# A change to a kernel

A Trainium2 kernel in raw Bass. Each change is traced through the code before it is run; then its result is given, and at the end why.

## The inputs

From the reference program:

~~~python
D_MODEL = 1024
BATCH = 1
SEQ = 512
DEPTH = 1
DIFF_HEADS = 4
DIFF_QK_DIM = 64
DIFF_V_DIM = 2 * DIFF_QK_DIM
DIFF_WIDTH = DIFF_HEADS * DIFF_V_DIM
MOBA_HEADS = 8
MOBA_HEAD_DIM = 64
MOBA_WIDTH = MOBA_HEADS * MOBA_HEAD_DIM
MOBA_BLOCK = 256
MOBA_TOPK = 3
MOBA_Q_CHUNK = 16
MIX_WIDTH = DIFF_WIDTH + MOBA_WIDTH
IN_WIDTH = 4 * DIFF_WIDTH + 4 * MOBA_WIDTH
N_BUCKETS = 32
MAX_DISTANCE = 128
N_BIAS_HEADS = DIFF_HEADS + MOBA_HEADS
Q_BLOCK = 128
NORM_EPS = 1e-6
SUBLN_EPS = 1e-5
NEG = -1e30
kernel_name = "hymba_diff_moba_hybrid"
_drawn_inputs = setup_inputs
def setup_inputs(seed: int = 0) -> dict:
    key = jax.random.key(seed)
    ks = jax.random.split(key, 8)
    x = jax.random.normal(ks[0], (BATCH, SEQ, D_MODEL), jnp.float32)
    norm_pre_g = 1.0 + 0.02 * jax.random.normal(ks[1], (DEPTH, D_MODEL), jnp.float32)
    w_in = jax.random.normal(ks[2], (DEPTH, D_MODEL, IN_WIDTH), jnp.float32) * D_MODEL ** -0.5
    diff_lambda = 0.1 * jax.random.normal(ks[3], (DEPTH, 4, DIFF_QK_DIM), jnp.float32)
    diff_subln_g = 1.0 + 0.02 * jax.random.normal(ks[4], (DEPTH, DIFF_V_DIM), jnp.float32)
    w_out = jax.random.normal(ks[5], (DEPTH, MIX_WIDTH, D_MODEL), jnp.float32) * MIX_WIDTH ** -0.5
    norm_post_g = 1.0 + 0.02 * jax.random.normal(ks[6], (DEPTH, D_MODEL), jnp.float32)
    rel_bias = 0.2 * jax.random.normal(ks[7], (N_BUCKETS, N_BIAS_HEADS), jnp.float32)
    return {"x": x, "norm_pre_g": norm_pre_g, "w_in": w_in, "diff_lambda": diff_lambda,
            "diff_subln_g": diff_subln_g, "w_out": w_out, "norm_post_g": norm_post_g,
            "rel_bias": rel_bias}
def setup_inputs(seed=0):
    import zlib
    import numpy as np
    out = dict(_drawn_inputs(seed))
    spreads = {}
    factors = {'diff_lambda': 8.0, 'diff_subln_g': 4.119, 'norm_post_g': 3.88}
    for name, (base, spread) in spreads.items():
        noise = np.random.default_rng([zlib.crc32(name.encode()), seed]).standard_normal(out[name].shape)
        drawn = base * np.exp(spread * noise) if base else spread * noise
        out[name] = __import__('jax').numpy.asarray(drawn.astype(out[name].dtype))
    for name, factor in factors.items():
        out[name] = (out[name] * factor).astype(out[name].dtype)
    return out
~~~

## The kernel

This version passes the check below.

~~~python
import math
from contextlib import ExitStack
import concourse.bass as bass
from concourse import mybir
def bass_hymba_diff_moba_layer(
    nc: bass.Bass,
    x: bass.AP,
    norm_pre_g: bass.AP,
    w_in: bass.AP,
    diff_lambda: bass.AP,
    diff_subln_g: bass.AP,
    w_out: bass.AP,
    norm_post_g: bass.AP,
    rel_bias: bass.AP,
    out: bass.AP,
):
    fp32 = mybir.dt.float32
    fp16 = mybir.dt.float16
    ALU = mybir.AluOpType
    ACT = mybir.ActivationFunctionType
    P = 128
    SEQ, DM = x.shape[1], x.shape[2]
    TILES = SEQ // P
    KT = DM // P
    WIDTH = SEQ
    DH = 64
    CHUNKS = WIDTH // P
    DIFF_HEADS = 4
    HEADS = rel_bias.shape[1]
    BUCKETS = rel_bias.shape[0]
    MAX_DISTANCE = 128
    NORM_EPS, SUBLN_EPS = 1e-6, 1e-5
    LAMBDA_INIT = 0.8 - 0.6 * math.exp(-0.3 * 0)
    MASKED = -3e38
    W_SCALE = 64.0
    Q_SCALE = DH ** -0.5 / W_SCALE
    U_SCALE = 1.0 / W_SCALE
    ROOT_MEAN = DM ** -0.5
    GATE_SCALE = 2.0 * W_SCALE
    D = WIDTH
    GROUPS = [("v", 0, 2 * D), ("q", 0, 0), ("k", 0, D), ("q", 1, 4 * D), ("k", 1, 5 * D), ("v", 1, 6 * D),
              ("g", 1, 7 * D), ("g", 0, 3 * D)]
    GROUP = {(kind, region): g for g, (kind, region, _) in enumerate(GROUPS)}
    IN_UNITS = len(GROUPS) * TILES
    Y_UNITS = 2 * TILES
    UNITS = IN_UNITS + Y_UNITS
    QUARTERS = 4 * (len(GROUPS) + 2)
    FIRST = [("v", 0, t) for t in range(TILES)] + [("q", 0, 0), ("q", 0, 1), ("k", 0, 0)]
    ORDER = FIRST + [("k", 0, 1), ("q", 0, 2), ("q", 0, 3), ("k", 0, 2), ("k", 0, 3)]
    ORDER += [(kind, 1, c) for half in ((0, 1), (2, 3)) for kind in "qk" for c in half]
    ORDER += [(kind, r, t) for kind, r in (("v", 1), ("g", 1), ("g", 0)) for t in range(TILES)]
    ORDER += [("y", half, t) for t in range(TILES) for half in range(2)]
    UNIT = {name: u for u, name in enumerate(ORDER)}
    FIRST_UNITS = len(FIRST)
    def unit_of(u):
        kind, region, i = ORDER[u]
        return kind, region, i, len(GROUPS) + region if kind == "y" else GROUP[kind, region]
    LAST_OF_GROUP = [max(u for u in range(UNITS) if unit_of(u)[3] == g) for g in range(len(GROUPS) + 2)]
    STEPS = [(0, t, c) for c in range(CHUNKS) for t in (3, 0, 2, 1)]
    STEPS += [(1, t, c) for t in range(TILES) for c in range(CHUNKS)]
    NSTEP = len(STEPS)
    SLOTS = NSTEP + 2
    HALF = NSTEP // 2
    MORE = [j for j in range(HALF) if j % 2 == 0] + [20, 22] + list(range(24, 32))
    shares = [(2, 2) if j in MORE else (2, 1) for j in range(SLOTS)]
    quarters = iter((u, q) for u in range(FIRST_UNITS, UNITS) for q in range(4))
    FILL = [tuple([next(quarters) for _ in range(n)] for n in share) for share in shares]
    FILL_END = [[u for part in FILL[j] for u, q in part if q == 3] for j in range(SLOTS)]
    WARM_UP = (8, 2, 8)
    XRES_SLOT = {29 + t: t for t in range(TILES)}
    STORE_SLOT = {32: 0, 33: 1}
    LAST_UNIT = UNITS - 1
    FILL_LAST = [uq for uq in quarters if uq[0] < LAST_UNIT]
    FILL_LAST.sort(key=lambda uq: (uq[0] == LAST_UNIT - 1) * (1 + uq[1] // 2))
    HALF_COLS = [slice(0, WIDTH // 2), slice(WIDTH // 2, WIDTH)]
    LAST_UNITS = [u for u, q in FILL_LAST if q == 3]
    SPLIT_AT_UNIT = [[4], [5, 6], [7, 8], [9, 10], [11], [12], [13]]
    SPLIT_SLOTS = [0, 1] + list(range(4, 12)) + list(range(13, 29))
    SPLIT_IN_SLOT = [[14 + n for n, slot in enumerate(SPLIT_SLOTS) if slot == j] for j in range(SLOTS)]
    TURN_ORDER = [(t, half) for t in range(TILES) for half in range(2)]
    TURN_SLOT = {26: [(0, 0), (0, 1)], 27: [(1, 0), (1, 1)], 31: [(2, 0), (2, 1)], 33: [(3, 0)]}
    POST_SLOT = {(r, n): r * HALF + 4 * n + 5 for r in range(2) for n in range(4)}
    X_PARTS = [2] + [1] * (TILES - 1)
    def x_count(t, part=0):
        return sum(X_PARTS[:t]) + part + 1
    def place(i):
        r, t, c = STEPS[i]
        return c * TILES + t if r == 0 else i
    def p_blocks(i):
        r, t, _ = STEPS[i]
        return (1 + r) * (t + 1)
    x_v = x[0].rearrange("(t p) d -> t p d", p=P)
    out_v = out[0].rearrange("(t p) d -> t p d", p=P)
    w_in_v = w_in[0].rearrange("(k p) n -> p k n", p=P)
    w_out_v = w_out[0].rearrange("(k p) n -> p k n", p=P)
    ROW = SEQ + P
    bias_rows = nc.dram_tensor("bias_rows", (HEADS, ROW), fp32, kind="Internal")
    def strip_view(lo, hi):
        return bass.AP(tensor=bias_rows, offset=lo * ROW, ap=[[1, P], [ROW, hi - lo], [1, SEQ]])
    def first_distance(b):
        exact = BUCKETS // 2
        if b <= exact:
            return b
        return next(n for n in range(exact, SEQ + 1)
                    if n == SEQ or min(exact + int(math.log(n / exact) / math.log(MAX_DISTANCE / exact)
                                                   * (BUCKETS - exact)), BUCKETS - 1) >= b)
    ctx = ExitStack()
    with ctx:
        def sb(name, shape, dt=fp32):
            return ctx.enter_context(nc.sbuf_tensor(name, shape, dt))
        def sem(name):
            return ctx.enter_context(nc.semaphore(name))
        arena = sb("arena", [P, 4 * DM])
        x_sb = arena[:, :].rearrange("p (t d) -> p t d", t=TILES)
        probs = arena[:, 0:2 * DM].rearrange("p (b m n) -> p b m n", b=2, m=2)
        p_halves = arena[:, 2 * DM:4 * DM].bitcast(fp16).rearrange("p (b n) -> p b n", b=2)
        area = sb("area", [P, 4 * DM])
        ht = area[:, :].bitcast(fp16).rearrange("p (h k s) -> p h k s", h=2, k=KT)
        y_sb = area[:, 2 * DM:4 * DM].rearrange("p (b d) -> p b d", b=2)
        stage = sb("stage", [P, 4, 2 * WIDTH])
        w_hi = sb("w_hi", [P, 3, KT, WIDTH], fp16)
        w_lo = sb("w_lo", [P, 3, KT, WIDTH], fp16)
        q_hi = sb("q_hi", [P, 2 * CHUNKS, SEQ], fp16)
        q_lo = sb("q_lo", [P, 2 * CHUNKS, SEQ], fp16)
        k_hi = sb("k_hi", [P, 2 * CHUNKS, SEQ], fp16)
        k_lo = sb("k_lo", [P, 2 * CHUNKS, SEQ], fp16)
        at = [q[:, 0:CHUNKS, :].rearrange("p c (e s) -> p (c e) s", s=P) for q in (q_hi, q_lo)]
        a_halves = [k_hi[:, 2 * b:2 * b + 2, :].rearrange("p c s -> p (c s)") for b in range(2)]
        v_hi = sb("v_hi", [P, TILES, 2 * WIDTH], fp16)
        v_lo = sb("v_lo", [P, TILES, 2 * WIDTH], fp16)
        gates = sb("gates", [P, 2, TILES, WIDTH])
        strips = sb("strips", [P, HEADS, SEQ])
        pt = sb("pt", [P, 2, 4 * TILES, P], fp16)
        g_row = sb("g_row", [P, DM])
        g_rows = g_row[0:KT, 0:P]
        g_cols = sb("g_cols", [P, KT])
        subln = sb("subln", [P, 2 * DH])
        tanh_sb = strips[:, 0:2, :]
        heads_out = sb("heads_out", [P, WIDTH])
        junk = sb("junk", [P, DM], fp16)
        ident = sb("ident", [P, P])
        negmax = sb("negmax", [P, NSTEP, 2])
        sums = sb("sums", [P, NSTEP, 2])
        rsums = sb("rsums", [P, NSTEP, 2])
        ratio = sb("ratio", [P, HALF])
        lam_in = sb("lam_in", [P, 4, DH])
        lam_dot = sb("lam_dot", [P, 2])
        lam_exp = sb("lam_exp", [P, 2])
        neglam = sb("neglam", [P, 1])
        minus_half = sb("minus_half", [P, 4])
        x_sq = sb("x_sq", [P, TILES])
        x_half_sq = sb("x_half_sq", [P, 1])
        x_ms = sb("x_ms", [P, TILES])
        x_rstd = sb("x_rstd", [P, TILES])
        sub_sq = sb("sub_sq", [P, DIFF_HEADS, TILES])
        sub_ms = sb("sub_ms", [P, DIFF_HEADS, TILES])
        sub_rstd = sb("sub_rstd", [P, DIFF_HEADS, TILES])
        y_sq = sb("y_sq", [P, TILES, 3])
        y_most = sb("y_most", [P, 1])
        y_part = sb("y_part", [P, TILES])
        y_ms = sb("y_ms", [P, TILES])
        y_rstd = sb("y_rstd", [P, TILES])
        bias_area = gates[0:HEADS, 0, :, :].rearrange("p t n -> p (t n)")
        row_sb = bias_area[:, 0:ROW]
        rel_t = bias_area[:, ROW:ROW + BUCKETS]
        unit_ps = ctx.enter_context(nc.psum_tensor("unit_ps", [P, 2, 512], fp32))
        score_ps = ctx.enter_context(nc.psum_tensor("score_ps", [P, 4, 512], fp32))
        o_ps = ctx.enter_context(nc.psum_tensor("o_ps", [P, 2, 512], fp32))
        def x_part(t, part):
            n = KT // X_PARTS[t]
            bank = 2 * (t % 2) + part
            banks = score_ps[:, bank:bank + 2 // X_PARTS[t], :]
            return (ht[:, :, part * n:(part + 1) * n, t * P:(t + 1) * P],
                    banks.rearrange("p b (k s) -> p (b k) s", s=P))
        x_loaded = [sem(f"x_loaded{t}") for t in range(TILES)]
        gpre_loaded = sem("gpre_loaded")
        g_turned = sem("g_turned")
        g_scaled = sem("g_scaled")
        gpost_loaded = sem("gpost_loaded")
        small_loaded = sem("small_loaded")
        rel_loaded = sem("rel_loaded")
        rows_stored = sem("rows_stored")
        strips_loaded = [sem(f"strips_loaded{r}") for r in range(2)]
        w_loaded = [sem(f"w_loaded{i}") for i in range(4)]
        xres_loaded = [sem(f"xres_loaded{t}") for t in range(TILES)]
        stored = [sem(f"stored{i}") for i in range(2)]
        stored_last = sem("stored_last")
        split_hi = sem("split_hi")
        split_lo = sem("split_lo")
        consts_ready = sem("consts_ready")
        ident_zero = sem("ident_zero")
        x_squared = sem("x_squared")
        x_half_squared = sem("x_half_squared")
        x_mean = sem("x_mean")
        x_rstd_ready = sem("x_rstd_ready")
        xs_ready = sem("xs_ready")
        ht_hi_ready = sem("ht_hi_ready")
        ht_ready = sem("ht_ready")
        unit_done = sem("unit_done")
        unit_read = sem("unit_read")
        unit_freed = sem("unit_freed")
        row_built = sem("row_built")
        row_masked = sem("row_masked")
        lam_dots = sem("lam_dots")
        lam_exps = sem("lam_exps")
        lam_ready = sem("lam_ready")
        score_ready = sem("score_ready")
        logits_ready = sem("logits_ready")
        exp_done = sem("exp_done")
        rsum_ready = sem("rsum_ready")
        ratio_ready = sem("ratio_ready")
        combined = sem("combined")
        xt_ready = sem("xt_ready")
        p_hi_ready = sem("p_hi_ready")
        p_split = sem("p_split")
        p_turned = [sem(f"p_turned{i}") for i in range(2)]
        values_done = sem("values_done")
        o_freed = sem("o_freed")
        sub_squared = sem("sub_squared")
        sub_mean = sem("sub_mean")
        sub_rstd_ready = sem("sub_rstd_ready")
        sub_scaled = sem("sub_scaled")
        gate_silu = sem("gate_silu")
        diff_gated = sem("diff_gated")
        gated = sem("gated")
        a_hi_ready = sem("a_hi_ready")
        a_split = sem("a_split")
        a_turned = [sem(f"a_turned{i}") for i in range(2)]
        y_weighted = sem("y_weighted")
        y_squared = sem("y_squared")
        y_part_ready = sem("y_part_ready")
        y_most_ready = sem("y_most_ready")
        last_half_done = [sem(f"last_half_done{i}") for i in range(2)]
        y_mean = sem("y_mean")
        y_rstd_ready = sem("y_rstd_ready")
        y_ready = sem("y_ready")
        diff_normed = sem("diff_normed")
        block = ctx.enter_context(nc.Block())
        @block.sync
        def _(sp):
            def load_quarter(n):
                if n >= 4:
                    sp.wait_ge(split_lo, n - 3)
                g, k = n // 4, 2 * (n % 4)
                if g < len(GROUPS):
                    col = GROUPS[g][2]
                    src = w_in_v[:, k:k + 2, col:col + WIDTH]
                else:
                    col = (g - len(GROUPS)) * WIDTH
                    src = w_out_v[:, k:k + 2, col:col + WIDTH]
                sp.dma_start(stage[:, n % 4, :].rearrange("p (k n) -> p k n", k=2), src)\
                    .then_inc(w_loaded[n % 4], 16)
            def turn_probs(i):
                n = p_blocks(i)
                if i >= 2:
                    sp.wait_ge(values_done, i - 1)
                sp.wait_ge(p_split, i + 1)
                sp.dma_start_transpose(pt[:, i % 2, 0:2 * n, :], p_halves[:, i % 2, 0:2 * n * P])\
                    .then_inc(p_turned[i % 2], 16)
            def turn_a(t, half):
                n = TURN_ORDER.index((t, half))
                if t >= 2:
                    sp.wait_ge(unit_done, UNIT["y", 1, t - 2] + 1)
                sp.wait_ge(a_split, n + 1)
                sp.dma_start_transpose(at[t % 2][:, 8 * half:8 * half + 8, :], a_halves[half])\
                    .then_inc(a_turned[half], 16)
            def store_rows(t):
                sp.wait_ge(y_ready, t + 1)
                sp.dma_start(out_v[t], y_sb[:, t % 2, :]).then_inc(stored[t % 2], 16)
            def load_x(t):
                sp.dma_start(x_sb[:, t, :], x_v[t]).then_inc(x_loaded[t], 16)
            load_x(0)
            sp.dma_start(g_rows[:, :], norm_pre_g[0].rearrange("(k p) -> k p", p=P)).then_inc(gpre_loaded, 16)
            load_quarter(0)
            load_quarter(1)
            load_x(1)
            load_quarter(2)
            load_quarter(3)
            load_x(2)
            load_x(3)
            with nc.allow_non_contiguous_dma(reason="32 x 12 table, transposed once"):
                sp.dma_start(rel_t, rel_bias.rearrange("b h -> h b")).then_inc(rel_loaded, 16)
            sp.dma_start(lam_in[:, :, :], diff_lambda[0].partition_broadcast(P)).then_inc(small_loaded, 16)
            sp.dma_start(subln[:, :], diff_subln_g[0].partition_broadcast(P)).then_inc(small_loaded, 16)
            for n in range(4, 9):
                load_quarter(n)
            sp.wait_ge(row_built, 1)
            sp.dma_start(bias_rows.ap(), row_sb).then_inc(rows_stored, 16)
            sp.wait_ge(rows_stored, 16)
            sp.dma_start(strips[:, 0:DIFF_HEADS, :], strip_view(0, DIFF_HEADS)).then_inc(strips_loaded[0], 16)
            for u in range(1, FIRST_UNITS):
                for n in SPLIT_AT_UNIT[u]:
                    load_quarter(n + 4)
            sp.dma_start(strips[:, DIFF_HEADS:HEADS, :], strip_view(DIFF_HEADS, HEADS)).then_inc(strips_loaded[1], 16)
            sp.wait_ge(g_turned, 1)
            sp.dma_start(g_row[:, :], norm_post_g[0].partition_broadcast(P)).then_inc(gpost_loaded, 16)
            for j in range(SLOTS):
                if 1 <= j <= NSTEP:
                    turn_probs(j - 1)
                for t, half in TURN_SLOT.get(j, []):
                    turn_a(t, half)
                for n in SPLIT_IN_SLOT[j]:
                    if n + 4 < QUARTERS:
                        load_quarter(n + 4)
                if j in XRES_SLOT:
                    t = XRES_SLOT[j]
                    sp.wait_ge(split_lo, QUARTERS)
                    sp.dma_start(stage[:, t, :], x_v[t]).then_inc(xres_loaded[t], 16)
                if j in STORE_SLOT:
                    store_rows(STORE_SLOT[j])
            turn_a(TILES - 1, 1)
            store_rows(TILES - 2)
            for half in range(2):
                cols = slice(half * WIDTH, (half + 1) * WIDTH)
                sp.wait_ge(y_ready, TILES + half)
                sp.dma_start(out_v[TILES - 1][:, cols], y_sb[:, (TILES - 1) % 2, cols]).then_inc(stored_last, 16)
            sp.wait_ge(stored[0], 16 * 2)
            sp.wait_ge(stored[1], 16)
            sp.wait_ge(stored_last, 16 * 2)
        @block.gpsimd
        def _(pool):
            nc.gpsimd.memset(ident[:, :], 0.0).then_inc(ident_zero, 1)
            nc.gpsimd.memset(minus_half[:, :], -0.5).then_inc(consts_ready, 1)
            pool.wait_ge(ident_zero, 1)
            nc.gpsimd.affine_select(out=ident[:, :], in_=ident[:, :], compare_op=ALU.not_equal, fill=1.0,
                                    base=0, pattern=[[-1, P]], channel_multiplier=1).then_inc(consts_ready, 1)
            pool.wait_ge(consts_ready, 2)
            for t in range(TILES):
                pool.wait_ge(x_squared, t + 1)
                if t == 0:
                    pool.wait_ge(x_half_squared, 1)
                    nc.gpsimd.tensor_tensor(x_ms[:, 0:1], x_sq[:, 0:1], x_half_sq[:, :], ALU.add)\
                        .then_inc(x_mean, 1)
                else:
                    nc.gpsimd.tensor_scalar(x_ms[:, t:t + 1], x_sq[:, t:t + 1], NORM_EPS, 1.0,
                                            ALU.add, ALU.mult).then_inc(x_mean, 1)
                pool.wait_ge(x_mean, t + 1)
                nc.gpsimd.tensor_tensor(x_rstd[:, t:t + 1], x_ms[:, t:t + 1], minus_half[:, 0:1],
                                        ALU.pow).then_inc(x_rstd_ready, 1)
            nc.gpsimd.memset(row_sb[:, 0:P - 1], MASKED).then_inc(row_masked, 1)
            pool.wait_ge(rel_loaded, 16)
            for b in range(BUCKETS):
                lo = first_distance(b)
                hi = first_distance(b + 1) if b + 1 < BUCKETS else SEQ + 1
                last = nc.gpsimd.tensor_copy(row_sb[:, P - 1 + lo:P - 1 + hi],
                                             rel_t[:, b:b + 1].to_broadcast([HEADS, hi - lo]))
                if b == BUCKETS - 1:
                    last.then_inc(row_built, 1)
            pool.wait_ge(small_loaded, 32)
            keep = (1.0 - LAMBDA_INIT) ** 2
            for c in range(DIFF_HEADS):
                pool.wait_ge(sub_squared, TILES * (c + 1))
                nc.gpsimd.tensor_scalar(sub_ms[:, c, :], sub_sq[:, c, :], 1.0 / (2 * DH * keep),
                                        SUBLN_EPS / keep, ALU.mult, ALU.add).then_inc(sub_mean, 1)
                pool.wait_ge(sub_mean, c + 1)
                nc.gpsimd.tensor_tensor(sub_rstd[:, c, :], sub_ms[:, c, :], minus_half[:, :],
                                        ALU.pow).then_inc(sub_rstd_ready, 1)
                pool.wait_ge(sub_rstd_ready, c + 1)
                rows = gates[:, 0, :, c * P:(c + 1) * P]
                nc.gpsimd.tensor_tensor(rows, rows, sub_rstd[:, c, :].unsqueeze(2).to_broadcast([P, TILES, P]),
                                        ALU.mult).then_inc(sub_scaled, 1)
                pool.wait_ge(sub_scaled, c + 1)
                nc.gpsimd.tensor_tensor(rows, rows, subln[:, :].unsqueeze(1).to_broadcast([P, TILES, P]),
                                        ALU.mult).then_inc(diff_normed, 1)
            for t in range(TILES):
                i = t
                pool.wait_ge(y_squared, 2 * i + 1)
                nc.gpsimd.tensor_scalar(y_part[:, t:t + 1], y_sq[:, t, 0:1], NORM_EPS * W_SCALE ** 2, 1.0,
                                        ALU.add, ALU.mult).then_inc(y_part_ready, 1)
                pool.wait_ge(y_part_ready, i + 1)
                pool.wait_ge(y_squared, 2 * (i + 1))
                if t < TILES - 1:
                    nc.gpsimd.tensor_tensor(y_ms[:, t:t + 1], y_sq[:, t, 1:2], y_part[:, t:t + 1],
                                            ALU.add).then_inc(y_mean, 1)
                else:
                    nc.gpsimd.tensor_tensor(y_most[:, :], y_sq[:, t, 1:2], y_part[:, t:t + 1],
                                            ALU.add).then_inc(y_most_ready, 1)
                    pool.wait_ge(y_most_ready, 1)
                    pool.wait_ge(y_squared, Y_UNITS + 1)
                    nc.gpsimd.tensor_tensor(y_ms[:, t:t + 1], y_sq[:, t, 2:3], y_most[:, :],
                                            ALU.add).then_inc(y_mean, 1)
                pool.wait_ge(y_mean, i + 1)
                nc.gpsimd.tensor_tensor(y_rstd[:, t:t + 1], y_ms[:, t:t + 1], minus_half[:, 0:1],
                                        ALU.pow).then_inc(y_rstd_ready, 1)
        @block.tensor
        def _(pe):
            def x_transposes(t, part=0):
                pe.wait_ge(xs_ready, x_count(t, part))
                if t >= 2:
                    pe.wait_ge(ht_ready, x_count(t - 2, X_PARTS[t - 2] - 1))
                n = KT // X_PARTS[t]
                for k in range(part * n, (part + 1) * n):
                    last = nc.tensor.transpose(score_ps[:, 2 * (t % 2) + k // 4, (k % 4) * P:(k % 4 + 1) * P],
                                               x_sb[:, t, k * P:(k + 1) * P], ident[:, :])
                last.then_inc(xt_ready, 1)
            def warm_up(n):
                for _ in range(n):
                    nc.tensor.matmul(unit_ps[:, 1, 0:P], ident[:, :], ident[:, :], start=True, stop=True)
            def unit_quarter(u, q):
                kind, half, i, g = unit_of(u)
                bank = unit_ps[:, u % 2, :]
                if q == 0:
                    if u >= IN_UNITS + 2:
                        pe.wait_ge(y_weighted, u - 1 - IN_UNITS)
                    elif u >= 2:
                        pe.wait_ge(unit_freed, u - 1)
                    if kind != "y":
                        pe.wait_ge(ht_ready, x_count(i if kind in "vg" else TILES - 1))
                if kind == "y" and q % 2 == 0:
                    pe.wait_ge(a_turned[q // 2], 16 * (i + 1))
                if (u, q) == (0, 2):
                    pe.wait_ge(ht_ready, 2)
                pe.wait_ge(split_lo, 4 * g + q + 1)
                for k in (2 * q, 2 * q + 1):
                    wh, wl = w_hi[:, g % 3, k, :], w_lo[:, g % 3, k, :]
                    if kind in "qk":
                        cols = slice(i * P, (i + 1) * P)
                        terms = [(wh[:, cols], ht[:, 0, k, :]), (wh[:, cols], ht[:, 1, k, :]),
                                 (wl[:, cols], ht[:, 0, k, :])]
                    elif kind == "y":
                        ah, al = (at[i % 2][:, 8 * (k // 4) + 4 * h + k % 4, :] for h in range(2))
                        terms = [(ah, wh), (ah, wl), (al, wh)]
                    else:
                        rows = slice(i * P, (i + 1) * P)
                        hh, hl = ht[:, 0, k, rows], ht[:, 1, k, rows]
                        terms = [(hh, wh), (hh, wl), (hl, wh)]
                    for n, (a, b) in enumerate(terms):
                        last = nc.tensor.matmul(bank, a, b, start=(k == 0 and n == 0),
                                                stop=(k == KT - 1 and n == 2))
                if q == 3:
                    last.then_inc(unit_done, 1)
            def scores(i):
                r, t, c = STEPS[i]
                ch, n = r * CHUNKS + c, (t + 1) * P
                pe.wait_ge(unit_freed, UNIT["q", r, c] + 1)
                pe.wait_ge(unit_freed, UNIT["k", r, c] + 1)
                if i >= 2:
                    pe.wait_ge(logits_ready, 2 * (i - 1))
                rows = slice(t * P, (t + 1) * P)
                for a, b, first, final in ((q_hi, k_hi, True, False), (q_hi, k_lo, False, False),
                                           (q_lo, k_hi, False, True)):
                    for m in range(2):
                        part = slice(m * DH, (m + 1) * DH)
                        last = nc.tensor.matmul(score_ps[:, 2 * (i % 2) + m, 0:n], a[part, ch, rows], b[part, ch, 0:n],
                                                start=first, stop=final)
                last.then_inc(score_ready, 1)
            def values(i):
                r, t, c = STEPS[i]
                o = i // 4
                if i % 4 == 0 and o >= 2:
                    pe.wait_ge(o_freed, o - 1)
                pe.wait_ge(unit_freed, UNIT["v", r, t] + 1)
                pe.wait_ge(p_turned[i % 2], 16 * (i // 2 + 1))
                width = 2 * DH // (1 + r)
                for m in range(1 + r):
                    col = (c if r else t) * P + m * width
                    lo = r * WIDTH + c * P + m * width
                    src = slice(lo, lo + width)
                    for k in range(t + 1):
                        block = m * (t + 1) + k
                        ph, pl = pt[:, i % 2, block, :], pt[:, i % 2, p_blocks(i) + block, :]
                        for n, (a, b) in enumerate(((ph, v_hi), (ph, v_lo), (pl, v_hi))):
                            last = nc.tensor.matmul(o_ps[:, o % 2, col:col + width], a, b[:, k, src],
                                                    start=(k == 0 and n == 0), stop=(k == t and n == 2))
                last.then_inc(values_done, 1)
            pe.wait_ge(consts_ready, 2)
            warm_up(WARM_UP[0])
            pe.wait_ge(gpre_loaded, 16)
            nc.tensor.transpose(unit_ps[:, 0, 0:KT], g_rows[:, :], ident[0:KT, 0:KT]).then_inc(g_turned, 1)
            warm_up(WARM_UP[1])
            for part in range(X_PARTS[0]):
                x_transposes(0, part)
            warm_up(WARM_UP[2])
            for u in range(FIRST_UNITS):
                for q in range(4):
                    unit_quarter(u, q)
                    if (u, q) == (0, 1):
                        x_transposes(1)
                if u + 2 < TILES:
                    x_transposes(u + 2)
            for j in range(SLOTS):
                if j == 0:
                    for u, q in FILL[0][0]:
                        unit_quarter(u, q)
                if j < NSTEP and j % 2 == 0:
                    scores(j)
                    scores(j + 1)
                if j > 0:
                    for u, q in FILL[j][0]:
                        unit_quarter(u, q)
                if j >= 2:
                    values(j - 2)
                for u, q in FILL[j][1]:
                    unit_quarter(u, q)
            def last_unit(half, k_half):
                _, region, t, g = unit_of(LAST_UNIT)
                bank = unit_ps[:, LAST_UNIT % 2, :] if half == 0 else score_ps[:, 0, :]
                cols = HALF_COLS[half]
                if k_half == 0:
                    pe.wait_ge(split_lo, QUARTERS)
                    if half == 0:
                        pe.wait_ge(y_weighted, LAST_UNIT - 1 - IN_UNITS)
                    else:
                        pe.wait_ge(logits_ready, 2 * NSTEP)
                pe.wait_ge(a_turned[k_half], 16 * (t + 1))
                for k in range(4 * k_half, 4 * k_half + 4):
                    wh, wl = w_hi[:, g % 3, k, cols], w_lo[:, g % 3, k, cols]
                    ah, al = (at[t % 2][:, 8 * k_half + 4 * h + k % 4, :] for h in range(2))
                    for n, (a, b) in enumerate(((ah, wh), (ah, wl), (al, wh))):
                        last = nc.tensor.matmul(bank[:, 0:WIDTH // 2], a, b, start=(k == 0 and n == 0),
                                                stop=(k == KT - 1 and n == 2))
                if k_half == 1:
                    last.then_inc(last_half_done[half], 1)
            for u, q in FILL_LAST:
                unit_quarter(u, q)
                if (u, q) == (LAST_UNIT - 1, 1):
                    last_unit(0, 0)
                    last_unit(1, 0)
            last_unit(0, 1)
            last_unit(1, 1)
        @block.scalar
        def _(act):
            last_square = []
            def square(dst, src, done, count, scale=ROOT_MEAN):
                if last_square:
                    act.wait_ge(*last_square.pop())
                n = src.shape[-1]
                nc.scalar.activation(junk[:, 0:n], src, ACT.Square, scale=scale, accum_out=dst).then_inc(done, 1)
                last_square.append((done, count))
            def split(n):
                g, k = n // 4, 2 * (n % 4)
                act.wait_ge(w_loaded[n % 4], 16 * (n // 4 + 1))
                if g >= 3:
                    act.wait_ge(unit_done, LAST_OF_GROUP[g - 3] + 1)
                src = stage[:, n % 4, :].rearrange("p (k n) -> p k n", k=2)
                if g < len(GROUPS):
                    if n == 0:
                        act.wait_ge(g_scaled, 1)
                    nc.scalar.activation(w_hi[:, g % 3, k, :], src[:, 0, :], ACT.Copy, scale=g_cols[:, k:k + 1])
                    nc.scalar.activation(w_hi[:, g % 3, k + 1, :], src[:, 1, :], ACT.Copy,
                                         scale=g_cols[:, k + 1:k + 2]).then_inc(split_hi, 1)
                else:
                    nc.scalar.activation(w_hi[:, g % 3, k:k + 2, :], src, ACT.Copy,
                                         scale=W_SCALE).then_inc(split_hi, 1)
            def unit(u):
                kind, r, i, g = unit_of(u)
                act.wait_ge(unit_done, u + 1)
                if kind == "y":
                    square(y_sq[:, i, r:r + 1], unit_ps[:, u % 2, :], y_squared, u - IN_UNITS + 1)
                    return
                src = unit_ps[:, u % 2, :]
                if kind == "g":
                    act.wait_ge(unit_freed, u - 1)
                    act.wait_ge(logits_ready, NSTEP)
                    if r == 0 and i >= 2:
                        act.wait_ge(diff_gated, i - 1)
                    ins = nc.scalar.activation(tanh_sb[:, u % 2, :], src, ACT.Tanh, scale=0.5 * U_SCALE)
                elif kind == "v":
                    ins = nc.scalar.activation(v_hi[:, i, r * WIDTH:(r + 1) * WIDTH], src, ACT.Copy,
                                               scale=U_SCALE)
                elif kind == "q":
                    ins = nc.scalar.activation(q_hi[:, r * CHUNKS + i, :], src, ACT.Copy, scale=Q_SCALE)
                else:
                    ins = nc.scalar.activation(k_hi[:, r * CHUNKS + i, :], src, ACT.Copy, scale=U_SCALE)
                ins.then_inc(unit_read, 1)
            def x_hi(t, part=0):
                act.wait_ge(xt_ready, x_count(t, part))
                dst, src = x_part(t, part)
                nc.scalar.activation(dst[:, 0], src, ACT.Copy).then_inc(ht_hi_ready, 1)
            def exps(i):
                r, t, c = STEPS[i]
                n = (t + 1) * P
                for m in range(2):
                    act.wait_ge(logits_ready, 2 * i + m + 1)
                    nc.scalar.activation(probs[:, i % 2, m, 0:n], probs[:, i % 2, m, 0:n], ACT.Exp,
                                         bias=negmax[:, i, m:m + 1], scale=-1.0,
                                         accum_out=sums[:, place(i), m:m + 1]).then_inc(exp_done, 1)
            def p_hi(i):
                r, t, c = STEPS[i]
                n = (t + 1) * P
                if i >= 2:
                    act.wait_ge(p_turned[i % 2], 16 * (i // 2))
                if r == 0:
                    act.wait_ge(combined, i + 1)
                else:
                    act.wait_ge(exp_done, 2 * (i + 1))
                hi = p_halves[:, i % 2, 0:p_blocks(i) * P].rearrange("p (m n) -> p m n", m=1 + r)
                nc.scalar.activation(hi, probs[:, i % 2, 0:1 + r, 0:n], ACT.Copy).then_inc(p_hi_ready, 1)
            def a_hi(t, half):
                n = TURN_ORDER.index((t, half))
                if n >= 2:
                    act.wait_ge(a_turned[half], 16 * (n // 2))
                act.wait_ge(gated if half else diff_gated, t + 1)
                nc.scalar.activation(a_halves[half][:, 0:WIDTH], gates[:, half, t, :], ACT.Copy,
                                     scale=1.0 / GATE_SCALE).then_inc(a_hi_ready, 1)
            def x_square(t):
                act.wait_ge(x_loaded[t], 16)
                square(x_sq[:, t:t + 1], x_sb[:, t, 0:DM // X_PARTS[t]], x_squared, t + 1)
            x_square(0)
            split(0)
            x_hi(0, 0)
            x_hi(0, 1)
            split(1)
            x_square(1)
            split(2)
            split(3)
            x_square(2)
            x_hi(1)
            x_square(3)
            for u in range(FIRST_UNITS):
                if u + 2 < TILES:
                    x_hi(u + 2)
                for n in SPLIT_AT_UNIT[u]:
                    split(n)
                unit(u)
                if u == 2:
                    act.wait_ge(lam_dots, 2)
                    nc.scalar.activation(lam_exp[:, :], lam_dot[:, :], ACT.Exp).then_inc(lam_exps, 1)
            for j in range(SLOTS):
                if j >= 1 and j <= NSTEP:
                    p_hi(j - 1)
                if j < NSTEP:
                    exps(j)
                for t, half in TURN_SLOT.get(j, []):
                    a_hi(t, half)
                for n in SPLIT_IN_SLOT[j]:
                    split(n)
                for u in FILL_END[j]:
                    unit(u)
                for (r, c), s in POST_SLOT.items():
                    if s == j - 1 and r == 0:
                        act.wait_ge(o_freed, c + 1)
                        for t in range(TILES):
                            square(sub_sq[:, c, t:t + 1], gates[:, 0, t, c * P:(c + 1) * P], sub_squared,
                                   TILES * c + t + 1, scale=1.0)
            a_hi(TILES - 1, 1)
            for u in LAST_UNITS:
                unit(u)
            act.wait_ge(last_half_done[0], 1)
            square(y_sq[:, TILES - 1, 1:2], unit_ps[:, LAST_UNIT % 2, 0:WIDTH // 2], y_squared, Y_UNITS)
            act.wait_ge(last_half_done[1], 1)
            square(y_sq[:, TILES - 1, 2:3], score_ps[:, 0, 0:WIDTH // 2], y_squared, Y_UNITS + 1)
        @block.vector
        def _(dve):
            def split(n):
                g, k = n // 4, 2 * (n % 4)
                dve.wait_ge(split_hi, n + 1)
                src = stage[:, n % 4, :].rearrange("p (k n) -> p k n", k=2)
                if g < len(GROUPS):
                    nc.vector.scalar_tensor_tensor(w_lo[:, g % 3, k, :], src[:, 0, :], g_cols[:, k:k + 1],
                                                   w_hi[:, g % 3, k, :], ALU.mult, ALU.subtract)
                    nc.vector.scalar_tensor_tensor(w_lo[:, g % 3, k + 1, :], src[:, 1, :],
                                                   g_cols[:, k + 1:k + 2], w_hi[:, g % 3, k + 1, :], ALU.mult,
                                                   ALU.subtract).then_inc(split_lo, 1)
                else:
                    nc.vector.scalar_tensor_tensor(w_lo[:, g % 3, k:k + 2, :], src, W_SCALE,
                                                   w_hi[:, g % 3, k:k + 2, :], ALU.mult,
                                                   ALU.subtract).then_inc(split_lo, 1)
            def unit(u):
                kind, r, i, g = unit_of(u)
                src = unit_ps[:, u % 2, :]
                if kind == "y":
                    dve.wait_ge(y_squared, u - IN_UNITS + 1)
                    if u == IN_UNITS:
                        dve.wait_ge(gpost_loaded, 16)
                    if i >= 2:
                        dve.wait_ge(stored[i % 2], 16)
                    cols = slice(r * WIDTH, (r + 1) * WIDTH)
                    nc.vector.tensor_tensor(y_sb[:, i % 2, cols], src, g_row[:, cols], ALU.mult)\
                        .then_inc(y_weighted, 1)
                    return
                dve.wait_ge(unit_read, u + 1)
                if kind == "g" and r == 0:
                    nc.vector.scalar_tensor_tensor(tanh_sb[:, u % 2, :], tanh_sb[:, u % 2, :], 1.0, src,
                                                   ALU.add, ALU.mult).then_inc(unit_freed, 1)
                    dve.wait_ge(unit_freed, u + 1)
                    dve.wait_ge(diff_normed, DIFF_HEADS)
                    nc.vector.tensor_tensor(gates[:, 0, i, :], gates[:, 0, i, :], tanh_sb[:, u % 2, :],
                                            ALU.mult).then_inc(diff_gated, 1)
                    return
                if kind == "g":
                    ins = nc.vector.scalar_tensor_tensor(gates[:, r, i, :], tanh_sb[:, u % 2, :], 1.0, src,
                                                         ALU.add, ALU.mult)
                else:
                    if kind == "v":
                        hi, lo = (a[:, i, r * WIDTH:(r + 1) * WIDTH] for a in (v_hi, v_lo))
                    elif kind == "q":
                        hi, lo = (a[:, r * CHUNKS + i, :] for a in (q_hi, q_lo))
                    else:
                        hi, lo = (a[:, r * CHUNKS + i, :] for a in (k_hi, k_lo))
                    ins = nc.vector.scalar_tensor_tensor(lo, src, Q_SCALE if kind == "q" else U_SCALE, hi,
                                                         ALU.mult, ALU.subtract)
                ins.then_inc(unit_freed, 1)
            def x_norm(t, part=0):
                dve.wait_ge(x_rstd_ready, t + 1)
                n = DM // X_PARTS[t]
                cols = slice(part * n, (part + 1) * n)
                nc.vector.tensor_scalar(x_sb[:, t, cols], x_sb[:, t, cols], x_rstd[:, t:t + 1], 1.0,
                                        ALU.mult, ALU.mult).then_inc(xs_ready, 1)
            def x_lo(t, part=0):
                dve.wait_ge(ht_hi_ready, x_count(t, part))
                dst, src = x_part(t, part)
                nc.vector.tensor_tensor(dst[:, 1], src, dst[:, 0], ALU.subtract).then_inc(ht_ready, 1)
            def logits(i):
                r, t, c = STEPS[i]
                n = (t + 1) * P
                if i >= 2:
                    dve.wait_ge(p_hi_ready, i - 1)
                    dve.wait_ge(p_split, i - 1)
                dve.wait_ge(score_ready, i + 1)
                if i == HALF:
                    dve.wait_ge(strips_loaded[1], 16)
                for m in range(2):
                    h = c if r == 0 else DIFF_HEADS + 2 * c + m
                    nc.vector.tensor_tensor_reduce(out=probs[:, i % 2, m, 0:n], in0=score_ps[:, 2 * (i % 2) + m, 0:n],
                                                   in1=strips[:, h, 0:n][:, ::-1], scale=-1.0, scalar=-MASKED,
                                                   op0=ALU.add, op1=ALU.min,
                                                   accum_out=negmax[:, i, m:m + 1]).then_inc(logits_ready, 1)
            def normalizers(i):
                r, t, c = STEPS[i]
                n = (t + 1) * P
                dve.wait_ge(exp_done, 2 * (i + 1))
                nc.vector.reciprocal(rsums[:, place(i), :], sums[:, place(i), :]).then_inc(rsum_ready, 1)
                if r == 0:
                    dve.wait_ge(rsum_ready, i + 1)
                    if i == 0:
                        dve.wait_ge(lam_ready, 1)
                    nc.vector.scalar_tensor_tensor(ratio[:, i:i + 1], rsums[:, place(i), 1:2], neglam[:, :],
                                                   sums[:, place(i), 0:1], ALU.mult, ALU.mult)\
                        .then_inc(ratio_ready, 1)
                    dve.wait_ge(ratio_ready, i + 1)
                    p0, p1 = probs[:, i % 2, 0, 0:n], probs[:, i % 2, 1, 0:n]
                    nc.vector.scalar_tensor_tensor(p0, p1, ratio[:, i:i + 1], p0, ALU.mult,
                                                   ALU.add).then_inc(combined, 1)
            def p_lo(i):
                r, t, c = STEPS[i]
                n = (t + 1) * P
                dve.wait_ge(p_hi_ready, i + 1)
                hi, lo = (p_halves[:, i % 2, h * p_blocks(i) * P:(h + 1) * p_blocks(i) * P]
                          .rearrange("p (m n) -> p m n", m=1 + r) for h in range(2))
                nc.vector.tensor_tensor(lo, probs[:, i % 2, 0:1 + r, 0:n], hi, ALU.subtract)\
                    .then_inc(p_split, 1)
            def a_lo(t, half):
                dve.wait_ge(a_hi_ready, TURN_ORDER.index((t, half)) + 1)
                dve.wait_ge(gated if half else diff_gated, t + 1)
                nc.vector.scalar_tensor_tensor(a_halves[half][:, WIDTH:2 * WIDTH], gates[:, half, t, :],
                                               1.0 / GATE_SCALE, a_halves[half][:, 0:WIDTH], ALU.mult,
                                               ALU.subtract).then_inc(a_split, 1)
            def head_rows(r, n, dst):
                i0 = r * HALF + 4 * n
                o = i0 // 4
                dve.wait_ge(values_done, i0 + 4)
                dve.wait_ge(rsum_ready, i0 + 4)
                heads = 4 * (1 + r)
                f = rsums[:, i0:i0 + 4, 0] if r == 0 else rsums[:, i0:i0 + 4, :].rearrange("p i m -> p (i m)")
                nc.vector.tensor_tensor(dst, o_ps[:, o % 2, :].rearrange("p (h d) -> p h d", h=heads),
                                        f.unsqueeze(2).to_broadcast([P, heads, WIDTH // heads]),
                                        ALU.mult).then_inc(o_freed, 1)
            def gate_moba(t):
                if t:
                    dve.wait_ge(gated, t)
                head_rows(1, t, heads_out[:, :].rearrange("p (h d) -> p h d", h=2 * CHUNKS))
                dve.wait_ge(o_freed, TILES + t + 1)
                nc.vector.tensor_tensor(gates[:, 1, t, :], heads_out[:, :], gates[:, 1, t, :],
                                        ALU.mult).then_inc(gated, 1)
            def weigh_half(half, src):
                cols = slice(WIDTH + HALF_COLS[half].start, WIDTH + HALF_COLS[half].stop)
                nc.vector.tensor_tensor(y_sb[:, (TILES - 1) % 2, cols], src, g_row[:, cols], ALU.mult)\
                    .then_inc(y_weighted, 1)
            def finish_rows(t):
                i = t
                parts = 1 if t < TILES - 1 else 2
                dve.wait_ge(y_weighted, 2 * (i + 1) + (t == TILES - 1))
                dve.wait_ge(y_rstd_ready, i + 1)
                dve.wait_ge(xres_loaded[t], 16)
                for part in range(parts):
                    cols = slice(part * DM // parts, (part + 1) * DM // parts)
                    nc.vector.scalar_tensor_tensor(y_sb[:, t % 2, cols], y_sb[:, t % 2, cols],
                                                   y_rstd[:, t:t + 1], stage[:, t, cols], ALU.mult,
                                                   ALU.add).then_inc(y_ready, 1)
            dve.wait_ge(x_loaded[0], 16)
            nc.vector.tensor_tensor_reduce(out=heads_out[:, :], in0=x_sb[:, 0, DM // 2:], in1=x_sb[:, 0, DM // 2:],
                                           scale=1.0 / DM, scalar=NORM_EPS, op0=ALU.mult, op1=ALU.add,
                                           accum_out=x_half_sq[:, :]).then_inc(x_half_squared, 1)
            dve.wait_ge(g_turned, 1)
            nc.vector.tensor_scalar(g_cols[:, :], unit_ps[:, 0, 0:KT], W_SCALE, 1.0, ALU.mult,
                                    ALU.mult).then_inc(g_scaled, 1)
            dve.wait_ge(g_scaled, 1)
            x_norm(0, 0)
            x_norm(0, 1)
            split(0)
            x_lo(0, 0)
            x_lo(0, 1)
            split(1)
            x_norm(1)
            split(2)
            split(3)
            x_norm(2)
            x_lo(1)
            x_norm(3)
            dve.wait_ge(small_loaded, 32)
            dve.wait_ge(x_half_squared, 1)
            for i in range(2):
                nc.vector.tensor_tensor_reduce(out=heads_out[:, i * DH:(i + 1) * DH], in0=lam_in[:, 2 * i, :],
                                               in1=lam_in[:, 2 * i + 1, :], scale=1.0, scalar=0.0,
                                               op0=ALU.mult, op1=ALU.add,
                                               accum_out=lam_dot[:, i:i + 1]).then_inc(lam_dots, 1)
            for u in range(FIRST_UNITS):
                if u + 2 < TILES:
                    x_lo(u + 2)
                for n in SPLIT_AT_UNIT[u]:
                    split(n)
                unit(u)
                if u == 2:
                    dve.wait_ge(lam_exps, 1)
                    nc.vector.scalar_tensor_tensor(neglam[:, :], lam_exp[:, 1:2], -LAMBDA_INIT,
                                                   lam_exp[:, 0:1], ALU.add, ALU.subtract)\
                        .then_inc(lam_ready, 1)
            dve.wait_ge(strips_loaded[0], 16)
            for j in range(SLOTS):
                if j < NSTEP:
                    logits(j)
                if j >= 1 and j <= NSTEP:
                    p_lo(j - 1)
                for t, half in TURN_SLOT.get(j, []):
                    a_lo(t, half)
                if j < NSTEP:
                    normalizers(j)
                for (r, n), s in POST_SLOT.items():
                    if s == j and r == 1:
                        gate_moba(n)
                for (r, n), s in POST_SLOT.items():
                    if s == j - 1 and r == 0:
                        head_rows(0, n, gates[:, 0, :, n * P:(n + 1) * P])
                for t in range(TILES - 1):
                    if UNIT["y", 1, t] in (FILL_END[j - 1] if j else []):
                        finish_rows(t)
                for n in SPLIT_IN_SLOT[j]:
                    split(n)
                for u in FILL_END[j]:
                    unit(u)
            a_lo(TILES - 1, 1)
            for u in LAST_UNITS:
                unit(u)
                if u == UNIT["y", 1, TILES - 2]:
                    finish_rows(TILES - 2)
            dve.wait_ge(y_squared, Y_UNITS)
            weigh_half(0, unit_ps[:, LAST_UNIT % 2, 0:WIDTH // 2])
            dve.wait_ge(y_squared, Y_UNITS + 1)
            weigh_half(1, score_ps[:, 0, 0:WIDTH // 2])
            finish_rows(TILES - 1)
_INS = ["x", "norm_pre_g", "w_in", "diff_lambda", "diff_subln_g", "w_out", "norm_post_g", "rel_bias"]
def kernel(**inputs):
    import numpy as _np
    import concourse.bacc as _bacc
    from concourse import mybir as _mybir
    from concourse.bass_utils import run_bass_kernel_spmd as _run
    nc = _bacc.Bacc("TRN2", target_bir_lowering=False, num_devices=1)
    arrays, args = {}, []
    for name in _INS:
        a = _np.ascontiguousarray(inputs[name])
        arrays[f"in_{name}_dram"] = a
        args.append(nc.dram_tensor(f"in_{name}_dram", a.shape, _mybir.dt.from_np(a.dtype),
                                   kind="ExternalInput").ap())
    shape = arrays["in_x_dram"].shape
    args.append(nc.dram_tensor("out_dram", shape, _mybir.dt.float32, kind="ExternalOutput").ap())
    bass_hymba_diff_moba_layer(nc, *args)
    r = _run(nc, [arrays], core_ids=[0])
    return r.results[0]["out_dram"]
~~~

## The check

Each version is built for the chip and then run in the instruction-level simulator with its race detector on. The run must end, and the outputs must be finite and agree with the reference within bounds. A version can fail by a data race, a semaphore race, a deadlock, NaN or inf, wrong values, a read of memory that it has not written, or a refusal by the build. The simulator fills memory that was never written with NaN and refuses most reads of bytes that still belong to an earlier tile.

## Change 1, to the kernel above

~~~diff
--- before.py
+++ after.py
@@ -83,6 +83,23 @@
     X_PARTS = [2] + [1] * (TILES - 1)
     def x_count(t, part=0):
         return sum(X_PARTS[:t]) + part + 1
+    BANK = 512
+    BATCHES = [[0, 1, 2], [3, 4, 5], [6, 7], [8, 9, 10], [11, 12, 13], [14, 15], [16, 17, 18, 19, 20, 21],
+               [22, 23, 24], [25, 26], [27, 28], [29, 30], [31]]
+    BATCH_AT = {batch[0]: batch for batch in BATCHES}
+    BATCH_OF = {i: batch for batch in BATCHES for i in batch}
+    def score_places():
+        where = {}
+        for batch in BATCHES:
+            free = [BANK] * 4
+            for i in sorted(batch, key=lambda i: -STEPS[i][1]):
+                n = (STEPS[i][1] + 1) * P
+                for m in range(2):
+                    bank = next(b for b in range(4) if free[b] >= n)
+                    where[i, m] = (bank, BANK - free[bank])
+                    free[bank] -= n
+        return where
+    SCORE_AT = score_places()
     def place(i):
         r, t, c = STEPS[i]
         return c * TILES + t if r == 0 else i
@@ -434,16 +451,18 @@
                 ch, n = r * CHUNKS + c, (t + 1) * P
                 pe.wait_ge(unit_freed, UNIT["q", r, c] + 1)
                 pe.wait_ge(unit_freed, UNIT["k", r, c] + 1)
-                if i >= 2:
-                    pe.wait_ge(logits_ready, 2 * (i - 1))
+                if i in BATCH_AT and i > 0:
+                    pe.wait_ge(logits_ready, 2 * i)
                 rows = slice(t * P, (t + 1) * P)
                 for a, b, first, final in ((q_hi, k_hi, True, False), (q_hi, k_lo, False, False),
                                            (q_lo, k_hi, False, True)):
                     for m in range(2):
                         part = slice(m * DH, (m + 1) * DH)
-                        last = nc.tensor.matmul(score_ps[:, 2 * (i % 2) + m, 0:n], a[part, ch, rows], b[part, ch, 0:n],
+                        bank, col = SCORE_AT[i, m]
+                        last = nc.tensor.matmul(score_ps[:, bank, col:col + n], a[part, ch, rows], b[part, ch, 0:n],
                                                 start=first, stop=final)
-                last.then_inc(score_ready, 1)
+                if i == BATCH_OF[i][-1]:
+                    last.then_inc(score_ready, 1)
             def values(i):
                 r, t, c = STEPS[i]
                 o = i // 4
@@ -482,9 +501,8 @@
                 if j == 0:
                     for u, q in FILL[0][0]:
                         unit_quarter(u, q)
-                if j < NSTEP and j % 2 == 0:
-                    scores(j)
-                    scores(j + 1)
+                for i in BATCH_AT.get(j, ()):
+                    scores(i)
                 if j > 0:
                     for u, q in FILL[j][0]:
                         unit_quarter(u, q)
@@ -707,12 +725,13 @@
                 if i >= 2:
                     dve.wait_ge(p_hi_ready, i - 1)
                     dve.wait_ge(p_split, i - 1)
-                dve.wait_ge(score_ready, i + 1)
+                dve.wait_ge(score_ready, BATCHES.index(BATCH_OF[i]) + 1)
                 if i == HALF:
                     dve.wait_ge(strips_loaded[1], 16)
                 for m in range(2):
                     h = c if r == 0 else DIFF_HEADS + 2 * c + m
-                    nc.vector.tensor_tensor_reduce(out=probs[:, i % 2, m, 0:n], in0=score_ps[:, 2 * (i % 2) + m, 0:n],
+                    bank, col = SCORE_AT[i, m]
+                    nc.vector.tensor_tensor_reduce(out=probs[:, i % 2, m, 0:n], in0=score_ps[:, bank, col:col + n],
                                                    in1=strips[:, h, 0:n][:, ::-1], scale=-1.0, scalar=-MASKED,
                                                    op0=ALU.add, op1=ALU.min,
                                                    accum_out=negmax[:, i, m:m + 1]).then_inc(logits_ready, 1)
~~~

### Trace

1. The hunks in order.
- Hunk 1 adds `BANK`, `BATCHES`, `BATCH_AT`, `BATCH_OF` and `SCORE_AT`, which give each (step, m) a bank and a column of `score_ps`.
- Hunk 2 (`scores`) changes the reuse wait to `logits_ready >= 2 * i` at a batch's head, takes the matmul destination from `SCORE_AT`, and increments `score_ready` once per batch.
- Hunk 3 (tensor slot loop) issues a whole batch at the slot of its first step.
- Hunk 4 (`logits`) waits for the batch's number on `score_ready` and reads `score_ps[:, bank, col:col + n]`.

2. Placement, by hand. Region 0 has t = 3, 0, 2, 1 repeating.
- Batch [0,1,2] has widths 512, 128, 384. Step 0 takes banks 0 and 1, step 2 takes banks 2 and 3 at column 0, and step 1 takes banks 2 and 3 at column 384.
- Batch [3,4,5] has widths 256, 512, 128. Step 4 takes banks 0 and 1, step 3 takes bank 2 at columns 0 and 256, and step 5 takes bank 3 at columns 0 and 128.
- Batch [6,7]: step 6 takes banks 0 and 1; step 7 takes bank 2 at 0 and 256.
- Batches from 8 to 15 repeat this.
- Batch [16..21]: steps 20 and 21 fill banks 0 and 1 (256 each, both m in one bank). Steps 16 and 17 fill bank 2, 18 and 19 fill bank 3. Total 8·128 + 4·256 = 2048 columns, exactly four banks.
- Batch [22,23,24]: step 24 takes banks 0 and 1, step 22 bank 2, step 23 bank 3.
- [25,26], [27,28] and [29,30] use one bank per (step, m); [31] uses banks 0 and 1.

`next(...)` always finds a bank, no range crosses column 512, and ranges within a batch are disjoint. The batches cover 0 to 31 once.

3. Does DVE ever read a bank that PE is writing? The batch at 3 waits `logits_ready >= 6`, which is all six reductions of steps 0 to 2. The batch at 16 waits 32, and the batch at 31 waits 62. In the other direction `last.then_inc(score_ready, 1)` sits on the batch's final matmul, and the skill page "TensorE: Matmul & The Clock Gate" states that matmuls complete in program order. Steps 3, 4 and 5 wait 2, steps 16 to 21 wait 7, and step 31 waits 12. Both directions are closed by semaphores carried on engine instructions.

4. Before batch 0, `score_ps` held the x transposes. The q and k units wait `ht_ready >= x_count(TILES - 1)` = 5, so every `x_lo` has finished reading, and each `x_lo` itself waited for ACT's `x_hi`. At the far end, `last_unit(1, 0)` waits `logits_ready >= 2 * NSTEP` before writing bank 0. Both are closed.

5. Are the earlier scores possible without a cycle? The fill starts with unit 7.
- Slot 3 needs `k(0,1)`, unit 7. `FILL[0]` has four quarters, so it is complete at slot 0.
- Slot 8 needs unit 10. Slots 0 to 7 supply 28 quarters, units 7 to 13.
- Slot 11 needs unit 11, already supplied.
- Slot 16 now needs `k(1,3)`, unit 19, whose last quarter is number 52. Slots 0 to 14 supply 8·4 + 7·3 = 53, so it ends in slot 14. DVE frees it at the end of its slot 14.

No score waits for a unit that is issued later.

6. Does the wait `2 * i` close a loop? At slot j it needs `logits(j - 1)`, which is first in DVE slot j-1. DVE must have finished slot j-2, whose `gate_moba` at slot s waits for `values(s - 2)`, issued in PE slot s. All of that lies in PE slots up to j-2. `logits(j - 1)` also waits for `p_hi(j - 3)` and `p_lo(j - 3)`, which depend on `normalizers(j - 3)` and on older transposes. The old odd-numbered `scores(j + 1)` at an even slot j required the same `logits(j - 1)`. No cycle is found.

7. The accumulation flags. The loop is ordered by term outside and m inside:
`for a, b, first, final in ((q_hi, k_hi, True, False), ...): for m in range(2): ... start=first`.
Before, m = 0 and m = 1 had banks 2·(i%2) and 2·(i%2)+1. Can both groups now be open in one bank? Step 3 answers yes, both m in bank 2. Its six matmuls are:
- m=0, q_hi·k_hi, start, columns 0:256: written, bits set.
- m=1, q_hi·k_hi, start, columns 256:512. The skill page "PSUM — Partial Sum Buffer" says that `first_mm` clears the bits of the whole 2 KiB bank on the quadrants written, not the data. Both outputs cover 128 partitions, so the bits of columns 0:256 are cleared.
- m=0, q_hi·k_lo, no start, columns 0:256: bits clear, so it overwrites, and q_hi·k_hi is lost.
- m=1, q_hi·k_lo: bits set, adds.
- m=0, q_lo·k_hi: adds onto q_hi·k_lo.
- m=1, q_lo·k_hi: adds.

The result for m = 0 is q_hi·k_lo + q_lo·k_hi, only the fp16 rounding corrections. m = 1 is right.

8. How large is the damage? Step 3 is t = 1, head 0, map 0. Its real logits are q·k/8 of order one, and the stored ones are about a thousandth of that, so the softmax runs on the bias alone. The same happens in steps 5, 7, 9 (re-examined below), and wherever both m share a bank. Step 9 is like step 1, with banks 2 and 3, and is sound; it leaves the list. The affected steps are 3, 5, 7, 11, 13, 15 and 16 to 23. In region 1 these are the m = 0 MoBA heads of tiles 0 and 1. For tile 0 of region 1 all four chunks are hit. Everything stays finite: `negmax` comes from the same wrong logits, and sums are positive.

9. Sharing of a bank by different steps: step 1 completes in banks 2 and 3 before step 2 starts there. Step 2's start clears bits but not data, and step 1 needs no more accumulation. That sharing is sound.

10. A second hazard at the same place. The operands are `a[part, ...]` with partitions 0:64 and 64:128, so the two m run in different row tiles. The PSUM page says two TensorE writes from different row tiles into one bank × quadrant must be kept apart, and collide on hardware. In step 3 consecutive m matmuls target bank 2. Whether the race detector reports two accesses of one engine at disjoint columns is not shown. The printed lines make the value fault certain on every schedule, while this one depends on overlap.

11. `normalizers`, `p_hi` and `values` keep their counts, since `logits_ready` still rises twice per step. No new operand type appears: the changed matmul and DVE operands remain fp32 PSUM slices inside one bank.

12. Weighing. Placement, reuse waits and slot order close. The interleaved starts in one bank lose the main term of m = 0 in steps 3, 5, 7, 11, 13, 15 and 16 to 23 deterministically, giving finite but wrong attention. The row-tile collision on the same bank ranks second, as a possible fault. The forecast is wrong values.

Verdict before the run: it gives wrong values (chance of passing: 4 in 100).

### Result

The version failed with a data race.

~~~text
PsumBankConflict: PSUM bank conflict (core 0): PE WRITE(score_ps) and the earlier PE WRITE(score_ps) both use PSUM bank 4, partitions 0-31, and nothing orders them: the earlier instruction is PE instruction #316 and engine PE is only synchronized with PE instructions through #261. PSUM collision: two Tensor Engine matmuls from different row tiles (stationary operands at SBUF partitions 0 and 64, tiling mode 64x128) write the same PSUM bank quadrant (partitions 0-127 and 0-127) without ordering. The PE array runs different row tiles of one tiling mode concurrently; on trn2 this is NRT error 1004 (PSUM_COLLISION) at 4 or more fp32 columns per matmul and silently wrong sums at 1-2 columns.
Prior Instruction I-797 :  PE Matmult wait:S[logits_ready]>=6 out=[dt.float32@score_ps_set+1024:[[2048, 128], [1, 256]]] in=[dt.float16@k_hi_set:[[4096, 64], [1, 256]], dt.float16@q_hi_set+128:[[4096, 64], [1, 128]]] start_tensor_calc=True stop_tensor_calc=False tile_size=(64, 128) tile_position=(0, 0) 
Current Instruction I-798 :  PE Matmult out=[dt.float32@score_ps_set+1280:[[2048, 128], [1, 256]]] in=[dt.float16@k_hi_set+262144:[[4096, 64], [1, 256]], dt.float16@q_hi_set+262272:[[4096, 64], [1, 128]]] start_tensor_calc=True stop_tensor_calc=False tile_size=(64, 128) tile_position=(64, 0) 
~~~

## Trying a fix

Step 10 found it: `score_ps_set+1024` and `+1280` are step 3's m = 0 and m = 1, columns 0 and 256 of `score_ps` bank 2, PSUM bank 4, from row tiles 0 and 64. `score_places` must keep the two m in separate banks across a whole batch.

~~~diff
--- before.py
+++ after.py
@@ -96,5 +96,5 @@
                 n = (STEPS[i][1] + 1) * P
                 for m in range(2):
-                    bank = next(b for b in range(4) if free[b] >= n)
+                    bank = next(b for b in range(m, 4, 2) if free[b] >= n)
                     where[i, m] = (bank, BANK - free[bank])
                     free[bank] -= n
~~~

m = 0 now takes only banks 0 and 2, m = 1 only 1 and 3, so no bank sees both row tiles and step 7's interleaved starts also part. Space is the new risk: each m has 1024 columns. The six-step batch needs 4·128 + 2·256 = 1024, batch [22, 23, 24] puts 384 in one bank and 256 + 256 in the other, and the rest fit. Waits and slots are unchanged; a pass is likely. Chance of passing: 92 in 100.

The patched version passed the check.

The run confirms that the vector and tensor programs with the new placement end with no race and right values; the patched version was not run on a chip. The patch cures the fault: `range(m, 4, 2)` gives each m its own two banks, so no bank receives both row tiles. It adds no wait and gives up nothing of the change: the same batches, slots and single increment per batch remain.

## Why change 1 failed

The deciding rule is on the PSUM page and in the message: different row tiles may not write one bank × quadrant at the same time, and software must order them. Before the change `2 * (i % 2) + m` gave each m its own bank. A chip would be harmed: the page reports error 1004 at 4 or more columns.

The trace in hindsight. Step 10 named the right pair, banks and rule, then left it open: "Whether the race detector reports two accesses of one engine at disjoint columns is not shown". The check lists a race detector, and the PSUM page states the collision per bank × quadrant, so disjoint columns protect nothing. No wait stands between the m matmuls. Step 10 added that it "depends on overlap", and step 12 ranked it second; an unordered pair is flagged where it is issued, before any output is compared. Step 3 relied on matmuls completing in program order, which serves a reader waiting on the last one but does not keep row tiles from running together.

Step 9 is also wrong. It calls sharing between steps sound after looking only at steps 1 and 2, whose shared banks hold one m each. Step 16's m = 1 and step 17's m = 0 share bank 2 from different row tiles with no wait that orders them; the `unit_freed` waits of `scores(17)` do not wait for a matmul of step 16. The value fault of steps 7 and 8 follows from the page's `first_mm` rule, but no run shows it. The patched version has neither fault.

To carry over. When a change packs matmul outputs into shared PSUM banks, compare the start partitions of the stationary operands for every pair that shares a bank × quadrant: such a pair from different row tiles of one tiling mode needs separate banks, or a wait or an explicit drain between the two, whatever the columns. Rank such an unordered pair ahead of a value error that shows only in the output.
